# A change to a kernel

A Trainium2 kernel in Tile. Each change is traced through the code before it is run; then its result is given, and at the end why.

## The inputs

From the reference program:

~~~python
D_MODEL = 1024
BATCH = 1
SEQ = 1024
DEPTH = 1
CTX_LEN = 256
GRID_W = 64
D_CONV = 1024
CONV_W = 3
N_Q_HEADS = 8
N_KV_HEADS = 2
HEAD_DIM = 128
GROUP = N_Q_HEADS // N_KV_HEADS
ROPE_THETA = 10000.0
D_FF = 2816
Q_BLOCK = 128
EPS = 1e-6
N_MOD = 9
Q_W = N_Q_HEADS * HEAD_DIM
KV_W = N_KV_HEADS * HEAD_DIM
PIECE_WIDTHS = (D_CONV, D_CONV, D_CONV, Q_W, KV_W, KV_W, 2 * D_MODEL)
D_IN = int(sum(PIECE_WIDTHS))
SPLITS = tuple(int(s) for s in np.cumsum(PIECE_WIDTHS)[:-1])
kernel_name = "hybrid_shortconv_gqa_macaron_dit_layer"
_drawn_inputs = setup_inputs
def setup_inputs(seed: int = 0) -> dict:
    key = jax.random.key(seed)
    ks = jax.random.split(key, 24)
    def nrm(k, shape, scale):
        return jax.random.normal(k, shape, jnp.float32) * scale
    def gain(k, shape):
        return 1.0 + 0.1 * jax.random.normal(k, shape, jnp.float32)
    L = DEPTH
    return {
        "x": nrm(ks[0], (BATCH, SEQ, D_MODEL), 1.0),
        "c": nrm(ks[1], (BATCH, D_MODEL), 1.0),
        "ctx": nrm(ks[2], (BATCH, CTX_LEN, D_MODEL), 1.0),
        "c_ctx": nrm(ks[3], (D_MODEL,), 1.0),
        "w_mod": nrm(ks[4], (L, D_MODEL, N_MOD * D_MODEL), 0.5 * D_MODEL ** -0.5),
        "b_mod": nrm(ks[5], (L, N_MOD * D_MODEL), 0.02),
        "norm1_g": gain(ks[6], (L, D_MODEL)),
        "norm2_g": gain(ks[7], (L, D_MODEL)),
        "norm3_g": gain(ks[8], (L, D_MODEL)),
        "ffn1_w_in": nrm(ks[9], (L, D_MODEL, 2 * D_FF), D_MODEL ** -0.5),
        "ffn1_w_out": nrm(ks[10], (L, D_FF, D_MODEL), D_FF ** -0.5),
        "w_in": nrm(ks[11], (L, D_MODEL, D_IN), D_MODEL ** -0.5),
        "conv_w": nrm(ks[12], (L, CONV_W, D_CONV), CONV_W ** -0.5),
        "q_norm_g": gain(ks[13], (L, HEAD_DIM)),
        "k_norm_g": gain(ks[14], (L, HEAD_DIM)),
        "w_branch_conv": nrm(ks[15], (L, D_CONV, D_MODEL), D_CONV ** -0.5),
        "w_branch_attn": nrm(ks[16], (L, Q_W, D_MODEL), Q_W ** -0.5),
        "w_out": nrm(ks[17], (L, D_MODEL, D_MODEL), D_MODEL ** -0.5),
        "ffn2_w_in": nrm(ks[18], (L, D_MODEL, 2 * D_FF), D_MODEL ** -0.5),
        "ffn2_w_out": nrm(ks[19], (L, D_FF, D_MODEL), D_FF ** -0.5),
        "final_g": gain(ks[20], (D_MODEL,)),
    }
def setup_inputs(seed=0):
    import zlib
    import numpy as np
    out = dict(_drawn_inputs(seed))
    spreads = {}
    factors = {'ctx': 8.0,
     'c_ctx': 5.192,
     'b_mod': 2.722,
     'norm1_g': 3.453,
     'norm3_g': 4.015,
     'q_norm_g': 8.0,
     'k_norm_g': 8.0}
    for name, (base, spread) in spreads.items():
        noise = np.random.default_rng([zlib.crc32(name.encode()), seed]).standard_normal(out[name].shape)
        drawn = base * np.exp(spread * noise) if base else spread * noise
        out[name] = __import__('jax').numpy.asarray(drawn.astype(out[name].dtype))
    for name, factor in factors.items():
        out[name] = (out[name] * factor).astype(out[name].dtype)
    return out
~~~

## The kernel

This version passes the check below. Parts that the changes do not touch are left out, as marked.

~~~python
import math
from contextlib import ExitStack
import concourse.bass as bass
import concourse.tile as tile
from concourse import mybir
from concourse._compat import with_exitstack
from concourse.masks import make_identity
F32 = mybir.dt.float32
F32R = mybir.dt.float32r
I32 = mybir.dt.int32
AF = mybir.ActivationFunctionType
ALU = mybir.AluOpType
AX = mybir.AxisListType
PSUM = bass.MemoryType.PSUM
DRAM = bass.MemoryType.DRAM
P = 128
D = 1024
KD = D // P
L = 1024
CT = 256
FF = 2816
NH = FF // P
HD = 128
NQ = 8
NKV = 2
EPS = 1e-6
SCALE = HD ** -0.5
D_IN = 6656
O_BG, O_CG, O_VC, O_Q, O_K, O_V, O_GC, O_GA = 0, 1024, 2048, 3072, 4096, 4352, 4608, 5632
C0, C1, CC = ("l", 0, 512), ("l", 512, 512), ("c", 0, CT)
A_BUFS = 38
W_BUFS = 4
AHEAD = 2
SIDE_FROM = 6
STEPS = (0, 12, 12, 12, 10, 8, 14)
WAIT = 4
SLOT = 1024
@with_exitstack
def tile_dit_layer(
    ctx: ExitStack,
    tc: tile.TileContext,
    x: bass.AP,
    c: bass.AP,
    ctxt: bass.AP,
    c_ctx: bass.AP,
    w_mod: bass.AP,
    b_mod: bass.AP,
    norm1_g: bass.AP,
    norm2_g: bass.AP,
    norm3_g: bass.AP,
    ffn1_w_in: bass.AP,
    ffn1_w_out: bass.AP,
    w_in: bass.AP,
    conv_w: bass.AP,
    q_norm_g: bass.AP,
    k_norm_g: bass.AP,
    w_bc: bass.AP,
    w_ba: bass.AP,
    w_out: bass.AP,
    ffn2_w_in: bass.AP,
    ffn2_w_out: bass.AP,
    final_g: bass.AP,
    rope: bass.AP,
    out: bass.AP,
):
    nc = tc.nc
    strict = [False]
    class Engine:
        def __init__(self, engine):
            self.engine = engine
        def __getattr__(self, name):
            def issue(*args, **kw):
                inst = getattr(self.engine, name)(*args, **kw)
                if strict[0]:
                    tc.keep_in_program_order(inst)
                return inst
            return issue
    act, dve, pool, pe, sp = (Engine(e) for e in (nc.scalar, nc.vector, nc.gpsimd, nc.tensor, nc.sync))
    const = ctx.enter_context(tc.tile_pool(name="const", bufs=1))
    apool = ctx.enter_context(tc.tile_pool(name="apool", bufs=A_BUFS))
    wpool = ctx.enter_context(tc.tile_pool(name="wpool", bufs=5))
    tpool = ctx.enter_context(tc.tile_pool(name="tpool", bufs=11))
    spool = ctx.enter_context(tc.tile_pool(name="spool", bufs=4))
    psum = ctx.enter_context(tc.tile_pool(name="psum", bufs=4, space=PSUM))
    dram = ctx.enter_context(tc.tile_pool(name="dram", bufs=1, space=DRAM))
    n_tiles = [0]
    def uniq(s):
        n_tiles[0] += 1
        return f"{s}_{n_tiles[0]}"
    def atile(name, shape=(P, SLOT), dt=F32):
        return apool.tile(list(shape), dt, tag="A", name=uniq(name))
    def ttile(name, n=512, dt=F32):
        t = tpool.tile([P, 512], dt, tag="t", name=uniq(name))
        return t[:, :n]
    def small(name, n, dt=F32):
        return spool.tile([P, n], dt, tag=f"s{n}_{name}", name=uniq(name))
    def ps_s(n=512):
        return psum.tile([P, 512], F32, tag="s", name=uniq("ps"), bufs=5)[:, :n]
    def ps_t(n=512):
        return psum.tile([P, 512], F32, tag="t", name=uniq("pt"), bufs=2)[:, :n]
    def ps_o(n=512):
        return psum.tile([P, 512], F32, tag="o", name=uniq("po"), bufs=1)[:, :n]
    def matmul(out, w, x, start, stop, pinned=False):
        inst = pe.matmul(out, w, x, start=start, stop=stop)
        if pinned:
            tc.keep_in_program_order(inst)
    def transpose(out, in_, pinned=False):
        n = in_.shape[0]
        inst = pe.transpose(out, in_, ident[:n, :n])
        if pinned:
            tc.keep_in_program_order(inst)
    def load(out, in_, pinned=False):
        inst = sp.dma_start(out=out, in_=in_)
        if pinned:
            tc.keep_in_program_order(inst)
    ident = const.tile([P, P], F32, name="ident")
    make_identity(nc, ident[:])
    ones = const.tile([P, 1], F32, name="ones")
    dve.memset(ones[:], 1.0)
    ones_r = const.tile([P, 1], F32R, name="ones_r")
    act.copy(out=ones_r[:], in_=ones[:])
    cols = const.tile([P, P], F32, name="cols")
    bcol = const.tile([P, 72], F32, name="bcol")
    voff, n_vec = {}, [0]
    def load_vectors(group, rows):
        raw = ttile("vraw", P)
        r0 = 0
        for name, v in rows:
            n = v.shape[0] // P
            load(out=raw[r0 : r0 + n, :], in_=v.rearrange("(a b) -> a b", b=P))
            voff[name] = n_vec[0] + r0
            r0 += n
# ... lines 133 to 138 left out
    def col(name, k=0):
        o = voff[name] + k
        return cols[:, o : o + 1]
    silu_c = const.tile([P, 16], F32, name="silu_c")
    act.activation(out=silu_c[:], in_=cols[:, :16], func=AF.Silu)
    modl = const.tile([P, 72], F32, name="modl")
    modc = const.tile([P, 40], F32, name="modc")
    def split(src, hi, lo, lo_eng=None, hi_eng=None):
        if hi_eng is dve:
            dve.tensor_copy(out=hi, in_=src)
        else:
            act.copy(out=hi, in_=src)
        (lo_eng or dve).tensor_sub(out=lo, in0=src, in1=hi.bitcast(F32))
    def load_parts(name, src, pinned=False):
        t = atile(name, (P, 2, 512), F32R)
        raw = t[:, 1].bitcast(F32)
        load(raw, src, pinned)
        split(raw, t[:, 0], t[:, 1])
        return t
    def load_w(src, shape, lo_eng=None, pinned=False):
        raw = wpool.tile([P, SLOT], F32, tag="raw", name=uniq("raw"), bufs=3)
        hi = wpool.tile([P, SLOT], F32R, tag="wh", name=uniq("wh"), bufs=W_BUFS)
        lo = wpool.tile([P, SLOT], F32R, tag="wl", name=uniq("wl"), bufs=W_BUFS)
        a, b = shape
        n = a * b
        v = lambda t: t[:, :n].rearrange("p (a b) -> p a b", a=a)
        load(v(raw), src, pinned)
        split(raw[:, :n], hi[:, :n], lo[:, :n], lo_eng)
        return v(hi), v(lo)
    def load_cols(w, o, lo_eng=None, pinned=False):
        return load_w(w[:, o : o + P].rearrange("(k p) n -> p k n", p=P), (KD, P), lo_eng, pinned)
    def mm3(ps, terms, k0=0, k1=None):
        last = len(terms) - 1
        for i, (wh, wl, xh, xl) in list(enumerate(terms))[k0:k1]:
            matmul(ps, wh, xh, start=(i == 0), stop=False)
            matmul(ps, wh, xl, start=False, stop=False)
            matmul(ps, wl, xh, start=False, stop=(i == last))
    def rsqrt_cols(a, n):
        y = small("rs_y", n)
        t = small("rs_t", n)
        dve.tensor_scalar(
            out=y[:].bitcast(I32), in0=a.bitcast(I32), scalar1=-0.5, scalar2=1597463007.0,
            op0=ALU.mult, op1=ALU.add,
        )
        for _ in range(3):
            dve.scalar_tensor_tensor(out=t[:], in0=y[:], scalar=-0.5, in1=y[:], op0=ALU.mult, op1=ALU.mult)
            dve.tensor_mul(out=t[:], in0=t[:], in1=a)
            dve.scalar_tensor_tensor(out=y[:], in0=t[:], scalar=1.5, in1=y[:], op0=ALU.add, op1=ALU.mult)
        return y
    def rstd_cols(accs, n, dim):
        nt = n // P
        pss = ps_t(nt)
        for j in range(nt):
            for i, acc in enumerate(accs):
                matmul(
                    pss[:, j : j + 1], acc[:, j * P : (j + 1) * P], ones[:], start=(i == 0),
                    stop=(i == len(accs) - 1), pinned=True,
                )
        a = small("rs_a", nt)
        dve.tensor_scalar(out=a[:], in0=pss, scalar1=dim * EPS, scalar2=None, op0=ALU.add)
        return rsqrt_cols(a[:], nt)
    def bcast(y, n):
        pr = ps_t(n)
        for j in range(n // P):
            transpose(pr[:, j * P : (j + 1) * P], y[:, j : j + 1].to_broadcast([P, P]), pinned=True)
        return pr
    def later_mod(m, halves=(0, 1), streams=None):
        if streams is None:
            streams = (0, 1) if m < 5 else (0,)
        for half in halves:
# ... lines 209 to 234 left out
            for (ah, al), v in zip(parts, streams):
# ... lines 236 to 241 left out
                for j in range(4):
                    sp.dma_start(out=mcol[:, j : j + 1], in_=row[:1, j * P : (j + 1) * P])
                c0 = m * 8 + half * 4
                dve.tensor_add(out=mod[:, c0 : c0 + 4], in0=mcol[:], in1=bcol[:, c0 : c0 + 4])
            yield
    def fetch_mod(m, half):
        raws = []
        for kk in range(KD // 2):
            raw = atile("rawm", (P, 2, 512))
            o = m * D + half * 512
            load(out=raw[:], in_=w_mod[0, kk * 256 : (kk + 1) * 256, o : o + 512].rearrange("(a p) n -> p a n", p=P))
            raws.append(raw)
        return raws
    def column_adds(m, half, pm, streams):
        c0 = m * 8 + half * 4
        for i, v in enumerate(streams):
            dve.tensor_add(
                out=(modl, modc)[v][:, c0 : c0 + 4], in0=pm.rearrange("p (k v) -> p v k", v=len(streams))[:, i],
                in1=bcol[:, c0 : c0 + 4],
            )
# ... lines 262 to 276 left out
    def second_mod(m, half, raws):
# ... lines 278 to 288 left out
        pr = ps_s()
        matmul(pr[:1], ones_r[:], ah, start=True, stop=False)
        matmul(pr[:1], ones_r[:], al, start=False, stop=True)
        row = ttile("mrow")
        act.copy(out=row[:1], in_=pr[:1])
# ... lines 294 to 299 left out
    def norm_gain(name, m, gname):
        g = {}
        for s in "l" if m >= 5 else "lc":
            g[s] = const.tile([P, 8], F32, name=f"{name}_{s}")
            part_gain(g[s], m, gname, s, 0, 8)
        return g
    def part_gain(t, m, gname, s, a, b):
        mod, c0, o = (modl if s == "l" else modc), (m + 1) * 8, voff[gname]
        dve.tensor_scalar(
            out=t[:, a:b], in0=mod[:, c0 + a : c0 + b], scalar1=1.0, scalar2=math.sqrt(D), op0=ALU.add, op1=ALU.mult
        )
        dve.tensor_mul(out=t[:, a:b], in0=t[:, a:b], in1=cols[:, o + a : o + b])
    def half_gate(name, m):
        g = {}
        for s, mod in (("l", modl), ("c", modc)):
            if s == "c" and m >= 5:
                continue
            t = const.tile([P, 8], F32, name=f"{name}_{s}")
            dve.tensor_scalar(out=t[:], in0=mod[:, m * 8 : (m + 1) * 8], scalar1=0.5, scalar2=None, op0=ALU.mult)
            g[s] = t
        return g
    class Latents:
        def __init__(self, name):
            self.name, self.t = name, {}
        def pair(self, k, i):
            if (k, i) not in self.t:
                self.t[k, i] = atile(self.name, (P, 2, 512))
            return self.t[k, i]
        def __call__(self, k, ch):
            s, o, n = ch
            a = o % 512
            return self.pair(k % 4, o // 512)[:, k // 4, a : a + n]
    class Context:
        def __init__(self, name, dt=F32):
            self.t = [atile(name, (P, 4, CT), dt) for _ in range(2)]
        def __call__(self, k, ch=CC):
            return self.t[k // 4][:, k % 4]
    def sum_squares(xs, ch):
        n = ch[2]
        acc, acc2 = ttile("sq_acc", n), ttile("sq_acc2", n)
        for k in range(KD):
            sq = (acc, acc2)[k] if k < 2 else ttile("sq", n)
            act.activation(out=sq, in_=xs(k, ch), func=AF.Square)
            if k >= 2:
                a, eng = ((acc, dve), (acc2, pool))[k % 2]
                eng.tensor_add(out=a, in0=a, in1=sq)
        dve.tensor_add(out=acc, in0=acc, in1=acc2)
        return acc
    def modulated_norm(xs, hh, hl, ch, gain, mod, m):
        s, o, n = ch
        acc = sum_squares(xs, ch)
        yield
        y = rstd_cols([acc], n, D)
        yield
        pr = bcast(y, n)
        for k in range(KD):
            if k:
                yield
            t = ttile("nt", n)
            dve.tensor_mul(out=t, in0=xs(k, ch), in1=pr)
            dve.tensor_scalar(
                out=t, in0=t, scalar1=gain[s][:, k : k + 1], scalar2=mod[s][:, m * 8 + k : m * 8 + k + 1],
                op0=ALU.mult, op1=ALU.add,
            )
            split(t, hh(k, ch), hl(k, ch), dve if k % 3 == 0 else pool)
        yield
    mods = {"l": modl, "c": modc}
    def run(steps, n=None):
        if n is None:
            for _ in steps:
                pass
        else:
            for _ in range(n):
                next(steps, None)
    def out_pieces(w, js, spare=False):
        ws = {}
        for j in js:
            t = atile("raw") if spare else wpool.tile([P, SLOT], F32, tag="raw", name=uniq("raw"), bufs=3)
            load(t[:], w[j * P : (j + 1) * P, :])
            for half in range(2):
                wt = wpool.tile([P, 2, 512], F32R, tag="wh", name=uniq("wo"), bufs=W_BUFS)
                split(t[:, half * 512 : (half + 1) * 512], wt[:, 0], wt[:, 1])
                ws[j, half] = wt
        return ws
    class Winograd:
        def __init__(self, xs, gain, mod, m, pairs, plain=False, ahead=3, side_from=None):
            self.xs, self.gain, self.mod, self.m, self.plain = xs, gain, mod, m, plain
            self.r = {i: [None] * 4 for i in range(8)}
            self.n_ahead, self.side, self.started, self.n_left = ahead, None, [], 0
            self.source, self.ready = self.lefts(pairs, side_from), []
        def keep(self, i, k, src, lo_eng=None):
            t = atile(f"r{i}", (P, 2, 512), F32R)
            split(src, t[:, 0], t[:, 1], lo_eng)
            self.r[i][k] = t
        def modulated(self, out, k, ch, pr):
            dve.tensor_mul(out=out, in0=self.xs(k, ch), in1=pr)
            self.shifted(out, k)
        def shifted(self, out, k):
            act.activation(
                out=out, in_=out, func=AF.Identity, scale=self.gain[:, k : k + 1],
                bias=self.mod[:, self.m * 8 + k : self.m * 8 + k + 1],
            )
        def norm0(self, in_place=False):
            acc = sum_squares(self.xs, C0)
            yield
            y = rstd_cols([acc], 512, D)
            yield
            pr = bcast(y, 512)
            self.h0 = [self.xs.pair(k, 0) if in_place else atile("h0", (P, 2, 512)) for k in range(4)]
            for i in range(2):
                for k in range(4):
                    h = self.h0[k][:, i]
                    self.modulated(h, k + 4 * i, C0, pr)
                    self.keep(1 + i, k, h, pool if i else None)
                yield
        def square(self, d):
            if d == 0:
                self.acc = [ttile("sq_acc")]
            sq = self.acc[0] if d == 0 else ttile("sq")
            act.activation(out=sq, in_=self.xs(d, C1), func=AF.Square)
            if d == KD - 1:
                self.acc.append(sq)
            elif d:
                dve.tensor_add(out=self.acc[0], in0=self.acc[0], in1=sq)
        def norm1(self):
            y = rstd_cols(self.acc, 512, D)
            yield
            pr = bcast(y, 512)
            yield
            t12, t22 = {}, {}
            def scaled(k):
                t22[k] = ttile("h22")
                if self.plain:
                    self.r[0][k] = atile("h12", (P, 2, 512))
                    t12[k] = self.r[0][k][:, 0]
                else:
                    t12[k] = ttile("h12")
                for t, i in ((t12[k], k), (t22[k], k + 4)):
                    dve.tensor_mul(out=t, in0=self.xs(i, C1), in1=pr)
                    self.shifted(t, i)
            scaled(0)
            for k in range(4):
                f, b12, b22 = self.h0[k], t12[k], t22[k]
                t1, t2, t3 = ttile("nt"), ttile("nt"), ttile("nt")
                pool.tensor_sub(out=t1, in0=b12, in1=f[:, 0])
                self.keep(3, k, b22)
                dve.tensor_sub(out=t3, in0=b22, in1=b12)
                if k < 3:
                    scaled(k + 1)
                dve.tensor_sub(out=t2, in0=b22, in1=t1)
                self.keep(7, k, t3)
                self.keep(5, k, t1, pool)
                self.keep(6, k, t2)
                dve.tensor_sub(out=t2, in0=t2, in1=f[:, 1])
                self.keep(4, k, t2, pool)
                yield
        def part_second(self, k):
            t = self.r[0][k]
            h = atile("r0", (P, 2, 512), F32R)
            split(t[:, 0], h[:, 0], h[:, 1])
            self.r[0][k] = h
        def parts(self, k, ch):
            t = self.r[(1, 2, 0, 3)[2 * (ch == C1) + k // 4]][k % 4]
            return t[:, 0], t[:, 1]
        def lefts(self, pairs, side_from):
            def cols(src):
                t = wpool.tile([P, SLOT], F32, tag="raw", name=uniq("raw"), bufs=3)
                load(t[:].rearrange("p (k n) -> p k n", n=P), src.rearrange("(k p) n -> p k n", p=P))
                return t[:, :512], t[:, 512:]
            def parts(src):
                tag = "wh" if self.n_ahead == 4 and 4 <= self.n_left < 8 else "wl"
                self.n_left += 1
                t = wpool.tile([P, 2, 512], F32R, tag=tag, name=uniq(tag), bufs=W_BUFS)
                split(src, t[:, 0], t[:, 1], self.lo_eng)
                return t
            n = self.n_ahead
            for a, _ in pairs[:n]:
                yield from map(parts, cols(a))
            for j, (wa, wb) in enumerate(pairs):
                side = side_from is not None and j >= side_from
                a, b = cols(wa), cols(wb)
                s1, s2, s3 = ttile("s1"), ttile("s2"), ttile("s3")
                pool.tensor_add(out=s1, in0=b[0], in1=b[1])
                pool.tensor_sub(out=s2, in0=s1, in1=a[0])
                pool.tensor_sub(out=s3, in0=a[0], in1=b[0])
                if j >= n:
                    yield from map(parts, a)
                yield parts(s2)
                yield parts(s3)
                if side:
                    yield parts(b[0])
                yield parts(b[1])
                yield parts(s1)
                pool.tensor_sub(out=s2, in0=a[1], in1=s2)
                yield parts(s2)
                if side_from is not None and j == side_from - 1:
                    for wa, wb in pairs[:side_from]:
                        yield from map(parts, cols(wa) + cols(wb))
        def prefetch(self, n, lo_engines=(None, None)):
            while len(self.ready) < n:
                self.lo_eng = lo_engines[len(self.ready) % 2]
                w = next(self.source, None)
                if w is None:
                    break
                self.ready.append(w)
        def left(self):
            self.prefetch(4)
            return self.ready.pop(0)
        def terms(self, ps, w, i, k):
            r = self.r[i][k]
            wh, wl = (w[:, v, k * P : (k + 1) * P] for v in range(2))
            matmul(ps, wh, r[:, 0], start=k == 0, stop=False)
            matmul(ps, wh, r[:, 1], start=False, stop=False)
            matmul(ps, wl, r[:, 0], start=False, stop=k == 3)
        def product(self, i):
            w, ps = self.left(), ps_s()
            for k in range(4):
                self.terms(ps, w, i, k)
            if self.side:
                self.side(i, w)
            return ps
        def first(self):
            u, c = ttile("u"), ttile("c")
            act.copy(out=u, in_=self.product(1))
            dve.tensor_add(out=c, in0=u, in1=self.product(2))
            return u, c
        def start(self, norm):
            for _ in range(self.n_ahead):
                t = wpool.tile([P, 2, 512], F32, tag="wh", name=uniq("uc"), bufs=W_BUFS)
                u, c = t[:, 0], t[:, 1]
                act.copy(out=u, in_=self.product(1))
                run(norm, 1)
                dve.tensor_add(out=c, in0=u, in1=self.product(2))
                self.started.append((u, c))
            run(norm)
        def start_together(self):
            n = self.n_ahead
            ws = [self.ready.pop(0) for _ in range(2 * n)]
            uc = [atile("uc", (P, 2, 512)) for _ in range(n)]
            ps = [ps_s() for _ in range(n)]
            def together(i, js, ps):
                for k in range(4):
                    for j in js:
                        self.terms(ps[j], ws[2 * j + i - 1], i, k)
            for js in ((0, 1), (2, 3)):
                together(1, js, ps)
                yield
                for j in js:
                    act.copy(out=uc[j][:, 0], in_=ps[j])
                yield
            for js in ((0, 1), (2, 3)):
                p2 = {j: ps_s() for j in js}
                together(2, js, p2)
                yield
                for j in js:
                    dve.tensor_add(out=uc[j][:, 1], in0=uc[j][:, 0], in1=p2[j])
                    self.started.append((uc[j][:, 0], uc[j][:, 1]))
                yield
        def next_first(self):
            return self.started.pop(0) if self.started else self.first()
        def second(self, u):
            v, b = ttile("v"), ttile("b")
            dve.tensor_add(out=u, in0=u, in1=self.product(6))
            dve.tensor_add(out=v, in0=u, in1=self.product(7))
            if self.side:
                self.side(0, self.left())
            dve.tensor_sub(out=b, in0=v, in1=self.product(4))
            return v, b
        def third(self, u, v):
            p5 = self.product(5)
            dve.tensor_add(out=v, in0=v, in1=p5)
            dve.tensor_add(out=u, in0=u, in1=p5)
            dve.tensor_add(out=u, in0=u, in1=self.product(3))
            return u, v
        def ffn(self, w_o, gate, last_chunks, after):
            def hidden(a, b, j, ch):
                if j % 2 == 0:
                    t = atile("hid", (P, 2, 512), F32R)
                    g = t[:, 0], t[:, 1]
                else:
                    g = ttile("gh", dt=F32R), ttile("gl", dt=F32R)
                act.activation(out=a, in_=a, func=AF.Silu)
                dve.tensor_mul(out=a, in0=a, in1=b)
                split(a, *g)
                hid[j, ch] = g
            for pr in range(NH // 2):
                hid = {}
                js = (2 * pr, 2 * pr + 1)
                if pr == 0:
                    self.start(self.norm1())
# ... lines 590 to 597 left out
                for ch in (C0, C1) if pr < NH // 2 - 1 else last_chunks:
# ... lines 599 to 601 left out
                    for dt in range(KD):
# ... lines 603 to 605 left out
                        for j in (2 * pr, 2 * pr + 1):
                            wt = ws[j, dt // 4]
                            gh, gl = hid[j, full]
                            terms.append((wt[:, 0, c : c + P], wt[:, 1, c : c + P], gh[:, a : a + n], gl[:, a : a + n]))
                        mm3(po, terms)
                        dve.scalar_tensor_tensor(
                            out=xs(dt, ch), in0=po, scalar=gate[:, dt : dt + 1], in1=xs(dt, ch),
                            op0=ALU.mult, op1=ALU.add,
                        )
                        if pr == NH // 2 - 1:
                            after(ch, dt)
    xs, xc = Latents("x"), Context("xc")
    def fetch_tokens(ch):
        s, o, n = ch
        src = x[0] if s == "l" else ctxt[0]
        toks = []
        for j in range(n // P):
            t = atile("xtok")
            load(out=t[:], in_=src[o + j * P : o + (j + 1) * P, :])
            toks.append(t)
        return toks
    def turn_tokens(ch, toks, engines=("dve", "act")):
        s, o, n = ch
        for k in range(KD):
            pt = (ps_o if k % 2 else ps_t)(n)
            for j, t in enumerate(toks):
                transpose(pt[:, j * P : (j + 1) * P], t[:, k * P : (k + 1) * P])
            dst = (xc if s == "c" else xs)(k, ch)
            if engines[k % 2] == "act":
                act.copy(out=dst, in_=pt)
            else:
                dve.tensor_copy(out=dst, in_=pt)
            yield
    strict[0] = True
    load_vectors("b", [("b", b_mod[0])])
    raws10 = fetch_mod(1, 0)
    t0 = fetch_tokens(C0)
    raws00 = fetch_mod(0, 0)
    mod10, mod00 = first_mod(1, 0, raws10), first_mod(0, 0, raws00)
    def column_pairs(w, offsets):
        return [tuple(w[:, o : o + P] for o in ab) for ab in offsets]
    ffn_offsets = [(j * P, FF + j * P) for j in range(NH)]
    gain1 = {s: const.tile([P, 8], F32, name=f"gain1_{s}") for s in "lc"}
    half1 = Winograd(xs, gain1["l"], modl, 0, column_pairs(ffn1_w_in[0], ffn_offsets), ahead=4, side_from=SIDE_FROM)
    def squares(ch, turn):
        accs = [ttile("sq_acc")]
        for k in range(KD):
            run(turn, 1)
            sq = ttile("sq") if k else accs[0]
            act.activation(out=sq, in_=xs(k, ch), func=AF.Square)
            if k == KD - 1:
                accs.append(sq)
            elif k:
                pool.tensor_add(out=accs[0], in0=accs[0], in1=sq)
            yield accs
# ... lines 661 to 676 left out
    def scaled(k, i):
        dve.tensor_mul(out=h0[k][:, i], in0=xs(k + 4 * i, C0), in1=pr)
    scaled(0, 0)
    scaled(1, 0)
# ... lines 681 to 721 left out
    xd = dram.tile([KD, P, L], F32, name="xd")
    cxd = dram.tile([2, P, 4 * CT], F32, name="cxd")
    hd = dram.tile([NH, P, L], F32, name="hd")
    zd = dram.tile([KD, P, L], F32, name="zd")
    yd = dram.tile([KD, P, L], F32, name="yd")
    gcd = dram.tile([KD, P, L], F32, name="gcd")
    gad = dram.tile([KD, P, L], F32, name="gad")
    for ch in (C0, C1):
        for k in range(KD):
            sp.dma_start(out=xd[k, :, ch[1] : ch[1] + 512], in_=xs(k, ch))
    for i in range(2):
        sp.dma_start(out=cxd[i], in_=xc.t[i][:].rearrange("p a b -> p (a b)"))
    hc = Context("h1ch", F32R), Context("h1cl", F32R)
    normc = modulated_norm(xc, *hc, CC, gain1, mods, 0)
    def all_later_mods():
        yield from later_mod(1, (1,), (1,))
        yield from later_mod(0, (1,), (1,))
        part_gain(gain1["c"], 0, "g1", "c", 4, 8)
        for _ in normc:
            yield
        for m in range(2, 9):
            yield from later_mod(m)
    steps = all_later_mods()
    hid_c = {}
    def side(j, bank=ps_o):
        pc = bank()
        def do(i, w):
            if i not in (0, 1, 2, 4):
                return
            dst, k0 = pc[:, :CT] if i in (1, 2) else pc[:, CT:], 4 * (i in (2, 4))
            for k in range(4):
                wh, wl = (w[:, v, k * P : (k + 1) * P] for v in range(2))
                xh, xl = hc[0](k0 + k), hc[1](k0 + k)
                matmul(dst, wh, xh, start=k0 + k == 0, stop=False)
                matmul(dst, wh, xl, start=False, stop=False)
                matmul(dst, wl, xh, start=False, stop=k0 + k == 7)
            if i == 4:
                if j % 2 == 0:
# ... lines 760 to 766 left out
    def spill(a, b, j, ch):
        act.activation(out=a, in_=a, func=AF.Silu)
        dve.tensor_mul(out=a, in0=a, in1=b)
        sp.dma_start(out=hd[j, :, ch[1] : ch[1] + 512], in_=a)
    c_acc = Context("cacc")
    def context_out(j):
        ws = out_pieces(ffn1_w_out[0], (j - 1, j), spare=True)
        half1.prefetch(3)
        g = hid_c.pop(j // 2)
        for d in range(0, KD, 2):
            po = ps_s()
# ... lines 778 to 788 left out
    for j in range(NH):
# ... lines 790 to 792 left out
        spill(c, b, j, C0)
        spill(*half1.third(u, v), j, C1)
        run(steps, STEPS[min(j, len(STEPS) - 1)])
        if j == SIDE_FROM - 1:
            for i in range(SIDE_FROM):
                do = side(i, ps_s)
                for step in (1, 2, 0, 4):
                    do(step, half1.left())
                if i % 2:
                    context_out(i)
        elif j >= SIDE_FROM and j % 2:
            context_out(j)
    gate1 = half_gate("gate1", 2)
    for d in range(0, KD, 2):
        t = ttile("cx")
        src = cxd[d // 4, :, (d % 4) * CT : (d % 4 + 2) * CT]
        sp.dma_start(out=t, in_=src)
        for e in range(2):
            te = t[:, e * CT : (e + 1) * CT]
            dve.scalar_tensor_tensor(
                out=te, in0=c_acc(d + e), scalar=gate1["c"][:, d + e : d + e + 1], in1=te, op0=ALU.mult, op1=ALU.add
            )
        sp.dma_start(out=src, in_=t)
    wi = w_in[0]
    mix_offsets = []
    for i in range(KD):
        mix_offsets += [(O_CG + i * P, O_VC + i * P), (O_BG + i * P, O_GC + i * P)]
        if i % 2:
            mix_offsets.append((O_GA + (i - 1) * P, O_GA + i * P))
    xs = Latents("x1")
    mix = Winograd(xs, None, modl, 3, column_pairs(wi, mix_offsets), plain=True)
    norms2, norm1, gain2 = mix.norm0(in_place=True), mix.norm1(), {}
    for ch in (C0, C1):
        o = ch[1]
        hs = []
        for j in range(NH):
            hs.append(load_parts("hid", hd[j, :, o : o + 512]))
        for k in range(KD):
            sp.dma_start(out=xs(k, ch), in_=xd[k, :, o : o + 512])
        n_done = 0
        for ds in ((0, 1, 2), (3, 4, 5), (6, 7)):
            ps = {d: ps_s() for d in ds}
            for j0, j1 in ((0, 8), (8, 16), (16, NH)):
                for d in ds:
                    wh, wl = load_w(
                        ffn1_w_out[0][j0 * P : j1 * P, d * P : (d + 1) * P].rearrange("(k p) n -> p k n", p=P),
                        (j1 - j0, P),
                    )
                    for j in range(j0, j1):
                        w, v = wh[:, j - j0], wl[:, j - j0]
                        matmul(ps[d], w, hs[j][:, 0], start=j == 0, stop=False)
                        matmul(ps[d], w, hs[j][:, 1], start=False, stop=False)
                        matmul(ps[d], v, hs[j][:, 0], start=False, stop=j == NH - 1)
                    n_done += 1
                    if ch == C0:
                        run(steps, 4)
                    elif n_done == 1:
                        run(steps)
                        gain2.update(norm_gain("gain2", 3, "g2"))
                        mix.gain = gain2["l"]
                    elif n_done in (2, 4, 6, 8):
                        run(norms2, 1)
            for d in ds:
                dve.scalar_tensor_tensor(
                    out=xs(d, ch), in0=ps[d], scalar=gate1["l"][:, d : d + 1], in1=xs(d, ch),
                    op0=ALU.mult, op1=ALU.add,
                )
                sp.dma_start(out=xd[d, :, o : o + 512], in_=xs(d, ch))
                if ch == C1:
                    mix.square(d)
    mix.prefetch(4)
    mix.start(norm1)
    h_ctx = Context("h2ch", F32R), Context("h2cl", F32R)
    xc = Context("xc2")
    for i in range(2):
        sp.dma_start(out=xc.t[i][:].rearrange("p a b -> p (a b)"), in_=cxd[i])
    normc2 = modulated_norm(xc, h_ctx[0], h_ctx[1], CC, gain2, mods, 3)
    def mixed():
        u, a0 = mix.next_first()
        v, b0 = mix.second(u)
        a1, b1 = mix.third(u, v)
        return (C0, a0, b0), (C1, a1, b1)
    def gate(dst, j, ch, g):
        act.activation(out=g, in_=g, func=AF.Sigmoid)
        sp.dma_start(out=dst[j, :, ch[1] : ch[1] + 512], in_=g)
    for i in range(KD):
        u = atile("u")
# ... lines 880 to 882 left out
        for ch, bg, gc in mixed():
# ... lines 884 to 893 left out
            dve.tensor_mul(out=y, in0=y, in1=bg)
            sp.dma_start(out=yd[i, :, o : o + 512], in_=y)
        if i % 2:
            for ch, g0, g1 in mixed():
                gate(gad, i - 1, ch, g0)
                gate(gad, i, ch, g1)
    for k in range(4):
        mix.part_second(k)
    def h_hi(k, ch):
        return h_ctx[0](k) if ch == CC else mix.parts(k, ch)[0]
    def h_lo(k, ch):
        return h_ctx[1](k) if ch == CC else mix.parts(k, ch)[1]
    def load_256(o):
        return [
            load_w(wi[h * 512 : (h + 1) * 512, o : o + 256].rearrange("(k p) n -> p k n", p=P), (4, 256))
            for h in range(2)
        ]
    def proj_256(ps, w, ch, o):
        mm3(ps, [
            (h_hi(k, ch)[:, o : o + P], h_lo(k, ch)[:, o : o + P], w[k // 4][0][:, k % 4], w[k // 4][1][:, k % 4])
            for k in range(KD)
        ])
# ... lines 916 to 919 left out
    def v_tile(kt):
        if kt < 2:
            return v_ctx[:, kt], v_ctx[:, 2 + kt]
        return v_hi[(kt - 2) // 4][:, (kt - 2) % 4], v_lo[(kt - 2) // 4][:, (kt - 2) % 4]
# ... lines 924 to 930 left out
    for i in range(2):
        sp.dma_start(out=rope_t[i][:], in_=rope[i])
    hg = atile("hg", (P, 2, HD))
    pg = ps_t(2 * P)
    for i, (name, f) in enumerate((("qg", math.sqrt(HD) * SCALE), ("kg", math.sqrt(HD)))):
        transpose(pg[:, i * P : (i + 1) * P], col(name).to_broadcast([P, P]))
        dve.tensor_scalar(out=hg[:, i], in0=pg[:, i * P : (i + 1) * P], scalar1=f, scalar2=None, op0=ALU.mult)
    def heads2(w, ch, g, dst):
# ... lines 939 to 941 left out
        for b in range(nt // 2):
# ... lines 943 to 947 left out
            for i in range(4):
# ... lines 949 to 951 left out
                )
            xt.append(xb)
        yield
        a = small("ssa", 2 * nt)
        dve.tensor_scalar(out=a[:], in0=ss[:], scalar1=HD * EPS, scalar2=None, op0=ALU.add)
        y = rsqrt_cols(a[:], 2 * nt)
        for b, xb in enumerate(xt):
            for i in range(4):
                xi = xb[:, i * HD : (i + 1) * HD]
# ... lines 961 to 1005 left out
    def conv_weights(*js):
        for j in js:
            w_conv[j] = load_cols(w_bc[0], j * P, pinned=j < 4)
    def conv_inputs(ch):
        ys[ch] = [load_parts("y", yd[k, :, ch[1] : ch[1] + 512], pinned=True) for k in range(KD)]
    before = iter(())
    for i, h in enumerate(heads()):
        run(before, 1)
        if i == NQ + 2:
# ... lines 1015 to 1018 left out
        before = h
# ... lines 1020 to 1023 left out
    def conv_out(js, between=lambda: None):
        for ch in (C0, C1):
            o = ch[1]
            for j in js:
                w = w_conv[j]
                between()
                ps, g = ps_s(), ttile("g")
                mm3(ps, [(w[0][:, k], w[1][:, k], ys[ch][k][:, 0], ys[ch][k][:, 1]) for k in range(KD)])
                sp.dma_start(out=g, in_=gcd[j, :, o : o + 512])
                dve.tensor_mul(out=g, in0=g, in1=ps)
                sp.dma_start(out=zd[j, :, o : o + 512], in_=g)
    conv_out((0, 1, 2))
    run(before)
# ... lines 1037 to 1041 left out
    class Unit:
        def __init__(self, hd, ch):
            self.hd, self.ch, self.g = hd, ch, hd // (NQ // NKV)
        def begin(self):
            o = self.ch[1]
            self.qs = wpool.tile([P, 2, 512], F32R, tag="wl", name=uniq("qs"), bufs=W_BUFS)
            split(q_f[self.hd][:, o : o + 512], self.qs[:, 0], self.qs[:, 1])
            self.pc = atile("pc", (P, 4, CT))
            self.pl = []
            self.rsum = small("rsum", 4)
        def scores(self, qt):
# ... lines 1053 to 1061 left out
            if self.hd == 0 and self.ch[1] == 0 and qt < 2:
                pl = wpool.tile([P, SLOT], F32, tag="raw", name=uniq("pl"), bufs=3)
            else:
                pl = atile("pl")
            self.pl.append(pl)
            for j in range(2):
                ps = ps_s()
                kh, kl = (t[:, j * 512 : (j + 1) * 512] for t in k_lat[g])
                mm3(ps, [(qh, ql, kh, kl)])
                dve.reduce_max(out=m3[:, j + 1 : j + 2], in_=ps, axis=AX.X)
                parts.append((pl[:, j * 512 : (j + 1) * 512], ps))
            dve.tensor_reduce(out=nm[:], in_=m3[:], axis=AX.X, op=ALU.max, negate=True)
            for j, (dst, ps) in enumerate(parts):
                act.activation(out=dst, in_=ps, func=AF.Exp, bias=nm[:], accum_out=rs[:, j : j + 1])
            dve.reduce_sum(out=self.rsum[:, qt : qt + 1], in_=rs[:], axis=AX.X)
        def turn(self, kt):
            pt = ps_t()
            for qt in range(4):
                src = self.pc[:, qt, kt * P : (kt + 1) * P] if kt < 2 else self.pl[qt][:, (kt - 2) * P : (kt - 1) * P]
                transpose(pt[:, qt * P : (qt + 1) * P], src)
            pts = wpool.tile([P, 2, 512], F32R, tag="wh", name=uniq("pts"), bufs=W_BUFS)
            split(pt, pts[:, 0], pts[:, 1])
            return pts
        def values(self, kt, pts):
            if kt == 0:
                self.po = ps_o()
            po = self.po
            vh, vl = (v[:, self.g * HD : (self.g + 1) * HD] for v in v_tile(kt))
            matmul(po, vh, pts[:, 0], start=(kt == 0), stop=False)
            matmul(po, vh, pts[:, 1], start=False, stop=False)
            matmul(po, vl, pts[:, 0], start=False, stop=(kt == 9))
        def output(self):
            rinv, of = small("rinv", 4), ttile("of")
            if self.ch[1] == 0:
                o_hi[self.hd], o_lo[self.hd] = atile("oh", dt=F32R), atile("ol", dt=F32R)
            dve.reciprocal(out=rinv[:], in_=self.rsum[:])
            pr = ps_t()
            for qt in range(4):
                transpose(pr[:, qt * P : (qt + 1) * P], rinv[:, qt : qt + 1].to_broadcast([P, P]))
            act.copy(out=of, in_=self.po)
            dve.tensor_mul(out=of, in0=of, in1=pr)
            o = self.ch[1]
            split(of, o_hi[self.hd][:, o : o + 512], o_lo[self.hd][:, o : o + 512])
        def second(self):
            turned = {}
            for kt in range(10 + AHEAD):
                if kt < 10:
                    turned[kt] = self.turn(kt)
                if kt >= AHEAD:
                    self.values(kt - AHEAD, turned.pop(kt - AHEAD))
                yield
            self.output()
# ... lines 1114 to 1116 left out
    def merge(j, ch):
        if j not in wa:
            wa[j] = load_cols(w_ba[0], j * P)
        w, o = wa[j], ch[1]
        ga, z = ttile("ga"), ttile("z")
        sp.dma_start(out=ga, in_=gad[j, :, o : o + 512])
        sp.dma_start(out=z, in_=zd[j, :, o : o + 512])
        ps = ps_s()
        mm3(ps, [
            (w[0][:, k], w[1][:, k], o_hi[k][:, o : o + 512], o_lo[k][:, o : o + 512]) for k in range(KD)
        ])
        dve.tensor_mul(out=ga, in0=ga, in1=ps)
        dve.tensor_add(out=ga, in0=ga, in1=z)
        split(ga, m_hi[j][:, o : o + 512], m_lo[j][:, o : o + 512])
    units = [Unit(hd, ch) for hd in range(NQ) for ch in (C0, C1)]
    u = units[0]
    u.begin()
    first_scores = iter(range(4))
    conv_out((KD - 2, KD - 1), lambda: u.scores(next(first_scores)))
    for u in units[1:]:
        before = units[units.index(u) - 1].second()
        u.begin()
        for qt in range(4):
            u.scores(qt)
            run(before, 3)
        run(before)
    before = units[-1].second()
    run(before, 4)
    merge(0, C0)
    run(before, 4)
    merge(1, C0)
    run(before)
    for j in range(KD):
        for ch in (C0, C1):
            if (j, ch) not in ((0, C0), (1, C0)):
                merge(j, ch)
    xs = Latents("x2")
    gain3 = norm_gain("gain3", 6, "g3")
    gate3 = half_gate("gate3", 8)
    fast = Winograd(xs, gain3["l"], modl, 6, column_pairs(ffn2_w_in[0], ffn_offsets))
    first = fast.norm0()
    for ch in (C0, C1):
        o = ch[1]
        for d in range(KD):
            w = load_cols(w_out[0], d * P)
            load(xs(d, ch), xd[d, :, o : o + 512])
            ps = ps_s()
            mm3(ps, [
                (w[0][:, k], w[1][:, k], m_hi[k][:, o : o + 512], m_lo[k][:, o : o + 512]) for k in range(KD)
            ])
            dve.scalar_tensor_tensor(
                out=xs(d, ch), in0=ps, scalar=modl[:, 40 + d : 41 + d], in1=xs(d, ch), op0=ALU.mult, op1=ALU.add
            )
            if ch == C1:
                fast.square(d)
                if d in (0, 1):
                    run(first, 1)
                if d == 2:
                    run(first)
    gf = const.tile([P, 8], F32, name="gfin")
    dve.tensor_scalar(
        out=gf[:], in0=cols[:, voff["gf"] : voff["gf"] + 8], scalar1=math.sqrt(D), scalar2=None, op0=ALU.mult
    )
    def final(ch):
        s, o, n = ch
        acc = sum_squares(xs, ch)
        yk = []
        for k in range(KD):
            y = atile("yf")
            act.activation(out=y[:, :n], in_=xs(k, ch), func=AF.Copy, scale=gf[:, k : k + 1])
            yk.append(y)
        rstd = rstd_cols([acc], n, D)
        yield
        for j in range(n // P):
            ot = atile("ot")
            for half in range(2):
# ... lines 1193 to 1198 left out
                else:
                    dve.tensor_scalar(out=oh, in0=pt, scalar1=rstd[:, j : j + 1], scalar2=None, op0=ALU.mult)
            sp.dma_start(out=out[0, o + j * P : o + (j + 1) * P, :], in_=ot[:])
    last_chunks = (C0, ("l", 512, 256), ("l", 768, 256))
    finals = [final(ch) for ch in last_chunks]
    def after2(ch, d):
        if ch == last_chunks[1] and d == KD - 1:
            run(finals[0], 1)
        if ch == last_chunks[2] and d == KD // 2:
            run(finals[0])
            run(finals[1], 1)
    fast.ffn(ffn2_w_out[0], gate3["l"], last_chunks, after2)
    run(finals[1])
    run(finals[2])
_INS = [
    "x", "c", "ctx", "c_ctx", "w_mod", "b_mod", "norm1_g", "norm2_g", "norm3_g", "ffn1_w_in", "ffn1_w_out",
    "w_in", "conv_w", "q_norm_g", "k_norm_g", "w_branch_conv", "w_branch_attn", "w_out", "ffn2_w_in",
    "ffn2_w_out", "final_g",
]
_OUTS = [((1, 1024, 1024), "float32")]
def _rope_tables():
    import numpy as np
    n_freq = HD // 4
    inv = (np.float32(10000.0) ** (-np.arange(n_freq, dtype=np.float32) / np.float32(n_freq))).astype(np.float32)
    pos = np.stack([np.arange(L) // 64, np.arange(L) % 64]).astype(np.float32)
    ang = (pos[:, None, :] * inv[None, :, None]).astype(np.float32)
    cos, sin = np.cos(ang), np.sin(ang)
    cs = np.stack([cos, cos], axis=1).reshape(HD, L)
    sn = np.stack([-sin, sin], axis=1).reshape(HD, L)
    t = np.stack([cs, sn]).astype(np.float32).reshape(2, HD, KD, P)
    return np.ascontiguousarray(t.transpose(0, 3, 2, 1))
def kernel(**inputs):
# ... lines 1231 to 1237 left out
    for name in _INS:
        a = _np.ascontiguousarray(inputs[name])
        arrays[f"in_{name}_dram"] = a
        args.append(nc.dram_tensor(f"in_{name}_dram", a.shape, _mybir.dt.from_np(a.dtype), kind="ExternalInput").ap())
    a = _rope_tables()
    arrays["in_rope_dram"] = a
    args.append(nc.dram_tensor("in_rope_dram", a.shape, _mybir.dt.from_np(a.dtype), kind="ExternalInput").ap())
    for i, (shape, dtype) in enumerate(_OUTS):
        dt = _mybir.dt.from_np(_np.dtype(dtype))
        args.append(nc.dram_tensor(f"out_{i}_dram", shape, dt, kind="ExternalOutput").ap())
    with _tile.TileContext(nc, schedule_with_timeline_sim=True) as tc:
        tile_dit_layer(tc, *args)
    r = _run(nc, [arrays], core_ids=[0])
    got = tuple(r.results[0][f"out_{i}_dram"] for i in range(len(_OUTS)))
    return got[0]
~~~

## The check

Each version is built for the chip and then run in the instruction-level simulator with its race detector on. The run must end, and the outputs must be finite and agree with the reference within bounds. A version can fail by a data race, a semaphore race, a deadlock, NaN or inf, wrong values, a read of memory that it has not written, or a refusal by the build. The simulator fills memory that was never written with NaN and refuses most reads of bytes that still belong to an earlier tile. Tile gives a tile its slot at its first write; tiles of one tag take their slots in the order in which the code first writes them, while other ready work may be reordered; a deadlock over slots is found when the kernel is built.

## Change 1, to the kernel above

~~~diff
--- before.py
+++ after.py
@@ -385,6 +385,7 @@
         def __init__(self, xs, gain, mod, m, pairs, plain=False, ahead=3, side_from=None):
             self.xs, self.gain, self.mod, self.m, self.plain = xs, gain, mod, m, plain
             self.r = {i: [None] * 4 for i in range(8)}
+            self.side_from = side_from
             self.n_ahead, self.side, self.started, self.n_left = ahead, None, [], 0
             self.source, self.ready = self.lefts(pairs, side_from), []
         def keep(self, i, k, src, lo_eng=None):
@@ -467,7 +468,7 @@
                 load(t[:].rearrange("p (k n) -> p k n", n=P), src.rearrange("(k p) n -> p k n", p=P))
                 return t[:, :512], t[:, 512:]
             def parts(src):
-                tag = "wh" if self.n_ahead == 4 and 4 <= self.n_left < 8 else "wl"
+                tag = "wh" if self.side_from and 4 <= self.n_left < 8 else "wl"
                 self.n_left += 1
                 t = wpool.tile([P, 2, 512], F32R, tag=tag, name=uniq(tag), bufs=W_BUFS)
                 split(src, t[:, 0], t[:, 1], self.lo_eng)
@@ -820,7 +821,7 @@
         if i % 2:
             mix_offsets.append((O_GA + (i - 1) * P, O_GA + i * P))
     xs = Latents("x1")
-    mix = Winograd(xs, None, modl, 3, column_pairs(wi, mix_offsets), plain=True)
+    mix = Winograd(xs, None, modl, 3, column_pairs(wi, mix_offsets), plain=True, ahead=4)
     norms2, norm1, gain2 = mix.norm0(in_place=True), mix.norm1(), {}
     for ch in (C0, C1):
         o = ch[1]
@@ -1153,7 +1154,7 @@
     xs = Latents("x2")
     gain3 = norm_gain("gain3", 6, "g3")
     gate3 = half_gate("gate3", 8)
-    fast = Winograd(xs, gain3["l"], modl, 6, column_pairs(ffn2_w_in[0], ffn_offsets))
+    fast = Winograd(xs, gain3["l"], modl, 6, column_pairs(ffn2_w_in[0], ffn_offsets), ahead=4)
     first = fast.norm0()
     for ch in (C0, C1):
         o = ch[1]
~~~

### Trace

1. Hunks in order.
 - `self.side_from = side_from` adds a Python attribute only.
 - The `parts` tag test becomes `self.side_from and 4 <= self.n_left < 8`. It chooses between the wpool tags `wh` and `wl`, which have `W_BUFS = 4` slots each.
 - `mix` gets `ahead=4`. This alters the order of `lefts`, the trips of `start`, and the number of `uc` tiles in tag `wh`.
 - `fast` gets `ahead=4`, with the same effects, followed by `fast.ffn`.

2. Tag test. `half1` has `side_from=SIDE_FROM`, which is 6 and truthy, so its lefts 4..7 stay in `wh`. `mix` and `fast` have None, so all their lefts stay in `wl`. The attribute is set before the generator first runs. Nothing changes for `half1`.

3. Does the order of lefts still match the products? `for a, _ in pairs[:n]` now yields 8 parts. `start` makes 4 trips of `product(1)` and `product(2)`, also 8. Afterwards `if j >= n` yields the a-parts only from pair 4, and `next_first` pops four started entries before calling `first()`. Within a pair the parts s2, s3, b[1], s1, s2 meet products 6, 7, 4, 5, 3. The values stay matched.

4. Norm interleave in `start`. `run(norm, 1)` runs four times instead of three: rstd, bcast, k=0, k=1. The closing `run(norm)` does k=2 and k=3. Products 1 and 2 read only `r[1]` and `r[2]`, written by `norm0`, so no operand is read early.

5. `wh` slots in `mix`. Four `uc` tiles fill all four slots. The earlier `load_w` tiles of the ffn1 output have all their readers issued before. Pairs 0..3 are consumed by i=0 (two calls of `mixed`) and i=1 (two more). The printed lines of that loop use `wl` and `raw`, not `wh`; lines 880-882 and 884-893 are left out. The next printed `wh` users, `load_256` and `load_cols`, come after the loop. No cycle shows here.

6. `wh` slots in `fast.ffn`. At pr=0, `self.start(self.norm1())` writes four `uc` tiles, so `wh` is full. js = (0, 1) needs pairs 0 and 1, which frees two slots. Pairs 2 and 3 remain held until pr=1, where js = (2, 3).
 The output loop reads `wt = ws[j, dt // 4]`, which has the keys and layout of `out_pieces`: (0,0), (0,1), (1,0), (1,1), all in tag `wh`. The call itself is in left-out lines, but the printed helper fixes the tag in both modes; `spare` moves only the raw tile. Four tiles are wanted and two slots are free, so (1,0) must wait.

7. Could later work free pair 2 first, since ready work may be reordered? Its last readers are the `hidden` calls for j=2, which write `atile("hid")` for both chunks.
 Slots of tag A: `fast` keeps `r[1]`..`r[7]`, 7 x 4 = 28 tiles, and x2 keeps 4 x 2 = 8, making 36 of `A_BUFS = 38`. Two remain, and the j=0 hid tiles of C0 and C1 hold both. `r[3]`..`r[7]` are needed by pairs still to come, as are `r[1]` and `r[2]` from pair 4 on.
 So the j=2 hid waits for the output matmuls of pr=0, and those include the j=1 terms, which need (1,0). This path is closed.

8. Could (0,0) be released instead? It is read by dt 0..3 of C0 and of C1. Every such `po` group carries both terms j=0 and j=1 in one `mm3`, so its bank stays open until (1,0) arrives. Reaching the C1 readers of (0,0) would hold the C0 groups dt 0..7 and C1 groups dt 0..3, 12 groups of one bank each. The three psum tags together have 5 + 2 + 1 = 8 slots, and the Trainium skill gives PSUM 8 banks per partition. This path is closed too.

9. Count against the base, where ahead=3. One `uc` (pair 2) stayed, so (0,0), (0,1), (1,0) had slots and only (1,1) waited. Groups dt 0..3 of both chunks need only (0,0) and (1,0). With the four C0 groups dt 4..7 open, a fifth bank can carry C1 dt 0..3, after which (0,0) frees a slot for (1,1). Which bank `po` takes is in the left-out lines 603-605, but the counts allow progress. With ahead=4 not one output group can finish.

10. Weighing. The tag test, left order and `mix` close. In `fast.ffn` a cycle remains: `ws` (1,0) waits for a `wh` slot, the slot waits for pair 2, pair 2 waits for a hid slot, and the hid slot waits for matmuls that need (1,0). No schedule avoids it, since it follows from slot counts. The forecast is a deadlock over slots, found at build. The remaining doubt is the unprinted call in `ffn`.

Verdict before the run: it deadlocks (chance of passing: 6 in 100).

### Result

The version deadlocked.

~~~text
DeadlockException: Deadlock detected!
Tile wl_3523_19939 (needed by I-19940, InstTensorCopy from kernel.py::73) is waiting for a slot of tag 'wl' of pool 'wpool' (bufs=4); all of that tag's slots are held by wl_3487_19711, wl_3491_19734, wl_3493_19752, wl_3521_19921.
Tile wo_3501_19785 (needed by I-19786, InstTensorCopy from kernel.py::73) is waiting for a slot of tag 'wh' of pool 'wpool' (bufs=4); all of that tag's slots are held by uc_3402_19363, uc_3424_19442, wo_3498_19777, wo_3499_19780.
Tile ps_3508_19831 (needed by I-19832, InstMatmult from kernel.py::73) is waiting for a slot of tag 's' of pool 'psum' (bufs=5); all of that tag's slots are held by ps_3503_19791, ps_3504_19799, ps_3505_19807, ps_3506_19815, ps_3507_19823.
Tile raw_3544_20065 (needed by I-20066, InstDMACopy from kernel.py::73) is waiting for a slot of tag 'raw' of pool 'wpool' (bufs=3); all of that tag's slots are held by raw_3500_19783, raw_3525_19956, raw_3526_19958.
If the tiles on a line above must be live at the same time, raise bufs= for their tag or give some of them another tag.
  line 1249, in kernel: with _tile.TileContext(nc, schedule_with_timeline_sim=True) as tc:
~~~

## Trying a fix

Steps 6 to 8 hold: uc_3402 and uc_3424 are the carried pairs 2 and 3, wo_3498 and wo_3499 are (0,0) and (0,1), and wo_3501 is (1,0). The fifth hunk's `ahead=4` set it off; `fast` must carry one pair only, while `mix` can keep four.

~~~diff
--- before.py
+++ after.py
@@ -1155,5 +1155,5 @@
     gain3 = norm_gain("gain3", 6, "g3")
     gate3 = half_gate("gate3", 8)
-    fast = Winograd(xs, gain3["l"], modl, 6, column_pairs(ffn2_w_in[0], ffn_offsets), ahead=4)
+    fast = Winograd(xs, gain3["l"], modl, 6, column_pairs(ffn2_w_in[0], ffn_offsets))
     first = fast.norm0()
     for ch in (C0, C1):
~~~

With three pairs ahead, `fast` carries one `uc` tile past pr=0, as in the passing kernel, so (0,0), (0,1) and (1,0) fit in `wh`. No pool grows. `mix` keeps `ahead=4`; its pairs are consumed before `load_256`, and the deadlock message names only tiles of the second FFN's numbers. The remaining risk is the left-out lines of the `mix` loop or an order that the first deadlock hid, which weighs little. Chance of passing: 90 in 100.

The patched version passed the check.

The run confirms that `ahead=3` for `fast` ends the block while `mix` keeps `ahead=4`; the patched version was not run on a chip. The patch cures the fault and gives up the fourth early pair in `fast`. "the fifth hunk's" is false: change 1 has four hunks, and this is the fourth. "must carry one pair only" holds for tag `wh`; `start` could store further pairs elsewhere.

## Why change 1 failed

By the stated Tile rule, tiles of one tag are first written in code order. Pair 2's products take tag `s` through `ps_s()`, and the code writes them after the sixteen output groups of pr=0. They stand behind the blocked groups and cannot run to release the carried `uc` tiles. Before the change, `ahead=3` left three `wh` slots, enough for the first C0 groups to finish.

On a chip. The build stops while the instructions are being ordered, so no program exists and nothing reaches a chip.

The trace in hindsight. The forecast of the trace was right. Steps 6 and 8 decided it: two slots for four `wo` tiles, and no output group able to finish without (1,0).

Step 10 has one link that the message does not bear out: "pair 2 waits for a hid slot". The message lists `wl`, `wh`, `s` and `raw`, not tag A. Pair 2 is stopped earlier, at its products, in tag `s`. Step 7 closes the path with the tag A count (28 + 8 = 36 of 38), which the message does not show as the block.

Recounted and sound: 8 early lefts, 12 groups in step 8, one waiting piece in step 9.

Steps 6 and 9 leaned on left-out lines in `ffn`. The result settles them: the pieces are in `wh`, and the open groups are in `s`. The patched version passed with `ahead=4` in `mix`, as step 5 expected.

To carry over. When a change keeps more tiles live in a slot tag that a later stage shares, count the slots left at that stage's first step. Then check whether the work that would free the kept tiles stands behind the blocked stage in another tag's write order, as here in PSUM tag `s`.
